# A change to a kernel

A Trainium2 kernel in Tile. Each change is traced through the code before it is run; then its result is given, and at the end why.

## The inputs

From the reference program:

~~~python
D_MODEL = 2048
BATCH = 1
SEQ = 512
DEPTH = 1
NSA_HEADS = 8
NSA_KV_GROUPS = 2
NSA_HG = NSA_HEADS // NSA_KV_GROUPS
NSA_DK = 128
NSA_WIDTH = NSA_HEADS * NSA_DK
KV_W = NSA_KV_GROUPS * NSA_DK
CMP_BLOCK = 32
CMP_STRIDE = 16
SEL_BLOCK = 64
SEL_TOPN = 16
WINDOW = 512
Q_BLOCK = 128
FORCE = 1e4
NEG = -1e30
RET_HEADS = 4
RET_DK = 256
RET_DV = 256
RET_WIDTH = RET_HEADS * RET_DV
RET_CHUNK = 128
ROPE_BASE = 10000.0
GN_EPS = 1e-6
MIX_WIDTH = NSA_WIDTH + RET_WIDTH
T5_BUCKETS = 32
T5_MAX_DIST = 128
D_FF = 4 * D_MODEL
NORM_EPS = 1e-6
IN_SIZES = [NSA_WIDTH, 6 * KV_W, 3 * NSA_HEADS, RET_HEADS * RET_DK, RET_HEADS * RET_DK, RET_WIDTH, RET_WIDTH]
D_IN = sum(IN_SIZES)
IN_OFFSETS = np.cumsum(IN_SIZES)[:-1].tolist()
kernel_name = "hymba_nsa_retention_sandwich_block"
_drawn_inputs = setup_inputs
def setup_inputs(seed: int = 0) -> dict:
    key = jax.random.key(seed)
    ks = jax.random.split(key, 20)
    f32 = jnp.float32
    def nrm(k, shape, scale):
        return jax.random.normal(k, shape, f32) * scale
    def gain(k):
        return 1.0 + nrm(k, (DEPTH, D_MODEL), 0.05)
    LDK = CMP_BLOCK * NSA_DK
    return {
        "x": nrm(ks[0], (BATCH, SEQ, D_MODEL), 1.0),
        "norm_mix_pre": gain(ks[1]),
        "w_in": nrm(ks[2], (DEPTH, D_MODEL, D_IN), D_MODEL ** -0.5),
        "cmp_pe_k": nrm(ks[3], (DEPTH, CMP_BLOCK, NSA_DK), 0.1),
        "cmp_w1_k": nrm(ks[4], (DEPTH, LDK, NSA_DK), LDK ** -0.5),
        "cmp_b1_k": nrm(ks[5], (DEPTH, NSA_DK), 0.02),
        "cmp_w2_k": nrm(ks[6], (DEPTH, NSA_DK, NSA_DK), NSA_DK ** -0.5),
        "cmp_pe_v": nrm(ks[7], (DEPTH, CMP_BLOCK, NSA_DK), 0.1),
        "cmp_w1_v": nrm(ks[8], (DEPTH, LDK, NSA_DK), LDK ** -0.5),
        "cmp_b1_v": nrm(ks[9], (DEPTH, NSA_DK), 0.02),
        "cmp_w2_v": nrm(ks[10], (DEPTH, NSA_DK, NSA_DK), NSA_DK ** -0.5),
        "t5_bias": nrm(ks[11], (T5_BUCKETS, NSA_HEADS), 0.2),
        "w_out": nrm(ks[12], (DEPTH, MIX_WIDTH, D_MODEL), MIX_WIDTH ** -0.5),
        "norm_mix_post": gain(ks[13]),
        "norm_mlp_pre": gain(ks[14]),
        "w_up": nrm(ks[15], (DEPTH, D_MODEL, D_FF), D_MODEL ** -0.5),
        "w_down": nrm(ks[16], (DEPTH, D_FF, D_MODEL), D_FF ** -0.5),
        "norm_mlp_post": gain(ks[17]),
    }
def setup_inputs(seed=0):
    import zlib
    import numpy as np
    out = dict(_drawn_inputs(seed))
    spreads = {}
    factors = {'cmp_pe_k': 8.0, 'cmp_b1_k': 56.422, 'cmp_b1_v': 7.102}
    for name, (base, spread) in spreads.items():
        noise = np.random.default_rng([zlib.crc32(name.encode()), seed]).standard_normal(out[name].shape)
        drawn = base * np.exp(spread * noise) if base else spread * noise
        out[name] = __import__('jax').numpy.asarray(drawn.astype(out[name].dtype))
    for name, factor in factors.items():
        out[name] = (out[name] * factor).astype(out[name].dtype)
    return out
~~~

## The kernel

This version passes the check below. Parts that the changes do not touch are left out, as marked.

~~~python
from collections import deque
from contextlib import ExitStack
import numpy as np
import concourse.bass as bass
import concourse.tile as tile
from concourse import mybir
from concourse._compat import with_exitstack
F32 = mybir.dt.float32
F32R = mybir.dt.float32r
AF = mybir.ActivationFunctionType
ALU = mybir.AluOpType
AX = mybir.AxisListType.X
P = 128
S = 512
NT = S // P
DM = 2048
KT = DM // P
DFF = 4 * DM
HA, NG, DK = 8, 2, 128
HR, DR = 4, 256
NCMP, STRIDE, CBLK = 31, 16, 32
NEG = -1e30
EPS = 1e-6
KC = 2
NSLAB = KT // KC
RD = 640
LAST = 384
OFF_KV = HA * DK
OFF_GATE = OFF_KV + 6 * NG * DK
OFF_QR = OFF_GATE + 3 * HA
# ... lines 31 to 33 left out
def shape_constants():
# ... lines 35 to 45 left out
    hot = np.zeros((33, 640), f)
    for m in range(640):
        d = S - 1 - m
        hot[bucket[d] if d >= 0 else 32, m] = 1.0
    misc = np.zeros((P, P + 1), f)
    misc[:, :P] = np.eye(P, dtype=f)
    misc[:, P] = np.arange(P) >= CBLK - 1
    return {"c_rot": rot, "c_dec": dec, "c_hot": hot, "c_misc": misc}
class Side:
    def __init__(self):
        self.units, self.a, self.b = [], 0, 0
        self.ga = self.gb = None
    def add(self, a, b, ready=lambda: True, ready_b=lambda: True):
        self.units.append((a, b, ready, ready_b))
    def first(self):
        while self.a < len(self.units) and self.a <= self.b + 1:
            if self.ga is None:
                if not self.units[self.a][2]():
                    return False
                self.ga = self.units[self.a][0]()
            if next(self.ga, "end") != "end":
                return True
            self.ga, self.a = None, self.a + 1
        return False
    def second(self):
        while self.b < self.a:
            if self.gb is None:
                if not self.units[self.b][3]():
                    return False
                self.gb = self.units[self.b][1]()
            if next(self.gb, "end") != "end":
                return True
            self.gb, self.b = None, self.b + 1
        return False
    def step(self):
        b = self.second()
        return self.first() or b
    def drain(self, units=None, firsts=0):
        while self.b < (len(self.units) if units is None else units) or self.a < firsts:
# ... lines 85 to 87 left out
def block_kernel(ctx: ExitStack, tc: tile.TileContext, x, norm_mix_pre, w_in, cmp_pe_k, cmp_w1_k, cmp_b1_k,
                 cmp_w2_k, cmp_pe_v, cmp_w1_v, cmp_b1_v, cmp_w2_v, t5_bias, w_out, norm_mix_post, norm_mlp_pre,
                 w_up, w_down, norm_mlp_post, c_rot, c_dec, c_hot, c_misc, out):
# ... lines 91 to 95 left out
    keep = ctx.enter_context(tc.tile_pool(name="keep", bufs=1))
    wctx = ExitStack()
    wr = wctx.enter_context(tc.tile_pool(name="wr", bufs=3, side="right"))
    dram = ctx.enter_context(tc.tile_pool(name="dram", bufs=1, space=bass.MemoryType.DRAM))
    mmctx, pctx = ExitStack(), ExitStack()
    mm = mmctx.enter_context(tc.tile_pool(name="mm", bufs=4, space=PS))
    pp = pctx.enter_context(tc.tile_pool(name="pp", bufs=1, space=PS, side="right"))
    misc = keep.tile([P, P + 1 + NT], F32, name="misc")
    ident = misc[:, :P]
    rowok = misc[:, P:P + 1]
    mhalf = misc[:, P + 1:]
    Hh = keep.tile([P, KT, S], F32R, name="Hh")
    Hl = keep.tile([P, KT, S], F32R, name="Hl")
    g3T = keep.tile([P, KT], F32, name="g3T")
    keep.tile([P, 8], F32, name="gap_h")
    mixd = dram.tile([DM, S], F32, name="mixd")
    ud = dram.tile([7, DFF // 512, P, 512], F32, name="ud")
    def split(hi, lo, src):
        nc.scalar.copy(hi, src)
        nc.vector.tensor_sub(lo, src, hi.bitcast(F32))
    def rows_of(t):
        return slice(t * P, (t + 1) * P)
    def wide(g, c0, n):
        return bass.AP(tensor=g.tensor, offset=g.offset + c0, ap=[[0, P], [1, n]])
    def mm3(ps, ah, al, bh, bl, first, last, more=False):
        nc.tensor.matmul(ps, ah, bh, start=first, stop=False, skip_group_check=more)
        nc.tensor.matmul(ps, ah, bl, start=False, stop=False, skip_group_check=more)
        nc.tensor.matmul(ps, al, bh, start=False, stop=last, skip_group_check=more)
    def inv_root(dst, ss, tmp, n, scale):
        nc.vector.tensor_scalar(tmp, ss, scale, EPS, op0=ALU.mult, op1=ALU.add)
        nc.gpsimd.tensor_tensor(dst, tmp, mhalf[:, :n], op=ALU.pow)
    def bank(tag, bufs=1):
        return pp.tile([P, S], F32, name=tag, tag=tag, bufs=bufs)
    class Slab:
        def __init__(self, w, row, cols, pool, scale=None):
            self.w, self.row, self.cols, self.pool, self.scale = w, row, cols, pool, scale
        def fetch(self, raw=None):
            self.raw = wr.tile([P, KC, S], F32, name="raw") if raw is None else raw
            n = 0
            for c0, c in self.cols:
                nc.sync.dma_start(self.raw[:, :, n:n + c], self.w[self.row:self.row + KC * P, c0:c0 + c].rearrange(
                    "(k p) n -> p k n", p=P))
                n += c
        def load(self):
            if not hasattr(self, "raw"):
                self.fetch()
            raw, n = self.raw, sum(c for _, c in self.cols)
            pool, width = self.pool()
            if pool is wp:
                hi, lo = (pool.tile([P, SL + 64], F32R, name=name)[:, :SL].rearrange("p (k n) -> p k n", k=KC)
# ... lines 146 to 161 left out
    def feat_major(slabs, nf, done, pool=None, before=None):
        ps = []
        def step(s):
            def work():
                if before:
                    before(s)
                if s == 0:
                    ps.extend((pool or mm).tile([P, S], F32, name="mm") for _ in range(nf))
# ... lines 170 to 180 left out
    def tok_major(slabs, width, done, pool=None, A=None, before=None):
        ah, al = A or (Hh, Hl)
        ps = []
        def step(s):
            def work():
                if before:
                    before(s)
                if s == 0:
                    ps.extend((pool or mm).tile([P, S], F32, name="mm") for _ in range(NT))
                sb = slabs[s]
                for t in range(NT):
                    for kk in range(KC):
                        k = s * KC + kk
                        mm3(ps[t][:, :width], ah[:, k, rows_of(t)], al[:, k, rows_of(t)], sb.hi[:, kk, :],
                            sb.lo[:, kk, :], k == 0, k == len(slabs) * KC - 1)
                    if s == len(slabs) - 1:
                        done(t, ps[t])
                    yield
            return work
        return [([slabs[s]], step(s)) for s in range(len(slabs))]
# ... lines 201 to 216 left out
    SPLIT = (11, 21, 11, 12, 11, 22, 11)
    ORDER = (0, 2, 1, 4, 3, 5, 6)
    SL = 1024
    class Ring:
        def __init__(self, *views):
            self.views = list(views)
        def take(self):
            self.views.append(self.views.pop(0))
            return self.views[-1]
    def halved(r):
        return [r[:, :SL], r[:, SL:]]
    class Feed:
        def __init__(self, phases, halves, ahead, tight, pool, place):
            self.phases, self.free, self.ahead, self.lent = phases, halves, ahead, []
            self.tight, self.pool, self.place = tight, pool, place
            self.room = SL + (64 if pool is wp else 128)
# ... lines 233 to 241 left out
        def by_dma(self, i):
            g, prod, _ = self.phases[i]
            return prod == 3 or prod == 6 and g in self.tight
        def late_sum(self, i):
            g, prod, source = self.phases[i]
            to, by = ADD[prod]
            src = source(by)
            k = src.shape[1] // 2
            for h in range(2):
                nc.gpsimd.dma_start(self.R[g, to, h].rearrange("p (k n) -> p k n", k=k), src[:, h * k:(h + 1) * k],
                                    accum_op=ALU.add)
        def load(self, most=99):
            while most and self.loads and self.free and self.loads[0][-1] <= self.n // 2 + self.ahead:
                most -= 1
                g, q, h, source, _ = self.loads.pop(0)
                r = self.R[g, q, h] = self.free.pop(0)
                src = source(q)
                k = src.shape[1] // 2
                nc.sync.dma_start(r.rearrange("p (k n) -> p k n", k=k), src[:, h * k:(h + 1) * k])
        def low(self):
            if self.held is None:
                return
            hi, lo, src, i, s = self.held
            nc.vector.tensor_sub(lo, src, hi.bitcast(F32))
            self.ready[2 * i + s] = (hi, lo)
            self.held = None
            for q in (11, 12, 21, 22):
                if self.last.get((self.phases[i][0], q)) == i:
                    r = self.R.pop((self.phases[i][0], q, s))
                    if all(r is not o for o in self.lent):
                        self.free.append(r)
        def advance(self):
# ... lines 274 to 278 left out
            g, prod, _ = self.phases[i]
# ... lines 280 to 282 left out
            src = self.R[g, SPLIT[prod], s]
            o = self.place(g, prod, s)
            hi = self.pool.tile([P, self.room], F32R, name="whi")[:, o:o + SL]
            lo = self.pool.tile([P, self.room], F32R, name="wlo")[:, o:o + SL]
            nc.scalar.copy(hi, src)
            self.low()
            self.held = hi, lo, src, i, s
# ... lines 290 to 294 left out
        def slab(self):
# ... lines 296 to 300 left out
            return self.ready.pop(self.at - 1)
# ... lines 302 to 304 left out
        def add(self, slabs, work):
            self.todo.append((self.at + slabs, work))
# ... lines 307 to 312 left out
    side = Side()
    class Driver:
        def __init__(self):
            self.steps, self.at = [], 0
        def run(self, upto=None, ahead=2, pump=None):
            upto = len(self.steps) if upto is None else upto
            while self.at < upto:
                need, work = self.steps[self.at]
                for sb in need:
                    self.load(sb)
                self.ahead(ahead)
                self.at += 1
                for c, _ in enumerate(work()):
                    if pump:
                        pump(c)
# ... lines 328 to 330 left out
        def ahead(self, n):
            i = self.at + 1
            while n > 0 and i < len(self.steps):
                for sb in self.steps[i][0]:
# ... lines 335 to 338 left out
    drv = Driver()
    gw = wctx.enter_context(tc.tile_pool(name="gapw", bufs=1, side="right"))
    gat = gw.tile([P, NT * 3 * HA + 48], F32, name="gat")[:, :NT * 3 * HA].rearrange("p (t h) -> p t h", t=NT)
    wp = wctx.enter_context(tc.tile_pool(name="wp", bufs=3, side="right"))
    pool_a = lambda: (wp, S)
    actx, rctx, ictx, xctx = ExitStack(), ExitStack(), ExitStack(), ExitStack()
    xp = xctx.enter_context(tc.tile_pool(name="start", bufs=1))
    def x_load(t, q):
        if q == 0:
            xts[t] = xp.tile([P, DM], F32, name="xt", tag="P", bufs=2)
# ... lines 349 to 351 left out
    ones = xp.tile([1, P], F32, name="ones")
# ... lines 353 to 356 left out
    g1 = xp.tile([1, DM], F32, name="g1", tag="P", bufs=2)
# ... lines 358 to 361 left out
    gb = xp.tile([P, DM], F32, name="gb", tag="big")
    def gain(q):
        c = slice(q * 512, (q + 1) * 512)
        ps = mm.tile([P, S], F32, name="mm")
        nc.tensor.matmul(ps, ones, g1[:, c], start=True, stop=True)
        return lambda: nc.vector.tensor_copy(gb[:, c], ps)
    def transposed(h, q, t):
        pt = bank("PT", 2)
        pt4 = pt.rearrange("p (j n) -> p j n", j=4)
        for j in range(4):
            nc.tensor.transpose(pt4[:, j, :], h[:, j * P:(j + 1) * P], ident)
        split(Hh[:, 4 * q:4 * q + 4, rows_of(t)], Hl[:, 4 * q:4 * q + 4, rows_of(t)], pt4)
    def x_square(t, q):
        if q == 0:
            hx[t] = xp.tile([P, DM if t % 2 else NG * 32 + DM], F32, name="h", tag="qT" if t % 2 else "kT")
            sx[t] = xp.tile([P, 8], F32, name="st", bufs=2)
# ... lines 378 to 385 left out
    vd = dram.tile([2, P, NT, 2, NG * DK], F32R, name="vd")
    def v_done(b, vst):
        def done(t, ps):
            g = gat[:, t, :]
            if b == 0:
                nc.scalar.activation(g, ps[:, NG * DK:NG * DK + 3 * HA], AF.Exp, scale=-1.0)
            v = vst().rearrange("p (a n) -> p a n", a=2)
            split(v[:, 0, :], v[:, 1, :], ps[:, :NG * DK])
            nc.gpsimd.dma_start(vd[:, :, t, b, :].rearrange("a p n -> p a n"), v)
            if b == 0:
                nc.vector.tensor_scalar_add(g, g, 1.0)
                nc.vector.reciprocal(g, g)
                if t == 0:
                    gc = g.rearrange("p (h b) -> p h b", b=3)[:, :, 0]
                    nc.vector.tensor_scalar_mul(gc, gc, rowok)
        return done
    ectx = ExitStack()
    ep = ectx.enter_context(tc.tile_pool(name="early", bufs=NSLAB, reuse_waits="tile"))
# ... lines 404 to 409 stand in the diff
    for q in (2, 3):
        c = slice(q * 512, (q + 1) * 512)
        nc.sync.dma_start(gb[:, c], wide(norm_mix_pre, q * 512, 512))
    v0[2].fetch()
    x_load(1, 0)
    x_load(1, 1)
    for i in range(3, NSLAB):
        v0[i].fetch(wp.tile([P, SL + 64], F32, name="raw", tag="whi" if i % 2 else "wlo")[:, :SL].rearrange(
            "p (k n) -> p k n", k=KC))
        if i in (3, 4):
            x_load(1, i - 1)
    for q in range(4):
        x_square(0, q)
# ... lines 423 to 431 left out
    for n in range(4 * NT):
# ... lines 433 to 441 left out
            x_scaled(scaled // 4, scaled % 4)
            scaled += 1
        if n < 2:
            v0[2 * n + 2].load()
            v0[2 * n + 3].load()
        if q < 2 and t + 1 < NT:
            x_square(t + 1, 2 * q)
            x_square(t + 1, 2 * q + 1)
        if q == 2 and t + 2 < NT:
            for i in range(4):
                x_load(t + 2, i)
        if n == 3:
            v1[0].fetch()
# ... lines 455 to 460 stand in the diff
        next(products, None)
        if q == 0:
# ... lines 463 to 476 stand in the diff
            h, c0 = q // 10 - 1, INC[n][q % 10 - 1]
            return w_in[h * 1024:(h + 1) * 1024, c0:c0 + 256].rearrange("(k p) n -> p k n", p=P)
        return source
    iearly = [(0, 0), (1, 0), (0, 1), (1, 1), (2, 0), (0, 2), (2, 1)]
    iphases = [((n, p) if p < 2 else n, p, in_source(n)) for n, p in iearly]
    iphases += [(n, p, in_source(n)) for n in range(len(INC)) for p in ORDER if (n, p) not in iearly]
    def in_place(g, p, s):
        return 56 if isinstance(g, int) and p == 6 and s else 16
    ifeed = Feed(iphases, more, 3, [], wp, in_place)
    ilater = Later()
    IA = [tuple(H[:, 0:8, 0:256] for H in (Hh, Hl)), tuple(H[:, 8:16, 0:256] for H in (Hh, Hl)),
          (sv[0], sv[1]), (sv[2], sv[3]), (sv[4], sv[5]), (sv[6], sv[7]),
          tuple(H[:, 8:16, 256:512] for H in (Hh, Hl))]
    def in_sums():
        add, sub = nc.vector.tensor_add, nc.vector.tensor_sub
# ... lines 492 to 505 left out
        def both(p, make):
# ... lines 507 to 512 left out
            for c in range(2):
                nc.scalar.copy(his[c][0], vs[c])
# ... lines 515 to 517 left out
        vs = [ip.tile([P, SL], F32, name="db", bufs=2).rearrange("p (k n) -> p k n", k=4) for _ in range(2)]
# ... lines 519 to 523 left out
    def in_done(n, p, ps):
        z = istate.setdefault(n, {})
        ps = ps.rearrange("p (f n) -> p f n", f=2)
        def part(i, j):
            return z[j].rearrange("p (f n) -> p f n", f=2)[:, :, i * 256:(i + 1) * 256]
        def store(j):
            nc.scalar.dma_start(pd[n, j], z[j])
        if p == 0:
            z[0] = ip.tile([P, SL], F32, name="da", bufs=3)
            nc.scalar.copy(part(1, 0), ps)
        elif p == 1:
            nc.scalar.copy(part(0, 0), ps)
        elif p == 2:
            z[1] = ip.tile([P, SL], F32, name="db", bufs=2)
            nc.scalar.copy(part(0, 1), ps)
# ... lines 539 to 549 left out
    def groups():
        sets = []
        for i, (g, p, _) in enumerate(iphases):
            n = g if isinstance(g, int) else g[0]
            more = p in (1, 6)
            if more:
                ps = held_in.pop((n, p))
# ... lines 557 to 560 left out
            for s in range(2):
                hi, lo = ifeed.slab()
                if s == 0 and sets:
                    in_done(*sets.pop())
                ilater.step()
                hi, lo = (v.rearrange("p (k n) -> p k n", k=4) for v in (hi, lo))
                xh, xl = IA[p]
                for f in range(2):
                    for kk in range(4):
                        k = 4 * s + kk
                        o = ps[:, f * 256:(f + 1) * 256]
                        start, last = k == 0 and not f and not more, k == 7 and f == 1
                        mm3(o, hi[:, kk, rows_of(f)], lo[:, kk, rows_of(f)], xh[:, k, :], xl[:, k, :], start, last,
                            more)
                    yield
            sets.append((n, p, ps))
        yield
# ... lines 578 to 584 stand in the diff
    drv.run(3, pump=sums)
    ifeed.load(4)
    drv.run(len(drv.steps) - 2, pump=sums)
    raws = [wr.tile([P, KC, S], F32, name="raw").rearrange("p k n -> p (k n)") for _ in range(3)]
# ... lines 589 to 598 stand in the diff
                next_up[i].fetch()
            raws = []
        if ifeed.at == 2 * len(iphases) and not hasattr(next_up[0], "hi"):
            next_up[0].load()
    assert not raws
# ... lines 604 to 632 stand in the diff
    kT = ap.tile([P, NG * 32 + DM], F32, name="kT")
    kS = kT[:, :NG * (32 + S)].rearrange("p (g n) -> p g n", g=NG)
    kW = kT[:, NG * (32 + S):].rearrange("p (g n) -> p g n", g=NG)
    nc.vector.memset(kS[:, :, 31:32], 0.0)
    vch = ap.tile([NCMP, NG * DK], F32R, name="vch")
    vcl = ap.tile([NCMP, NG * DK], F32R, name="vcl")
    def kv_load():
# ... lines 640 to 661 stand in the diff
        yield
        hid = bank("oT")
# ... lines 664 to 678 stand in the diff
        nc.vector.tensor_mul(z[:, 1, :], z[:, 1, :], z[:, 0, :])
        nc.scalar.activation(z[:, 2, :], z[:, 1, :], AF.Exp, scale=-2.0 * float(np.sqrt(2.0 / np.pi)))
        yield
        nc.vector.tensor_scalar_add(z[:, 2, :], z[:, 2, :], 1.0)
        nc.vector.reciprocal(z[:, 2, :], z[:, 2, :])
        nc.vector.tensor_mul(z[:, 3, :], z[:, 0, :], z[:, 2, :])
        yield
        o = bank("PT", 2)
        if i == 0:
            nc.tensor.matmul(o[:, :63], w2s, z[:, 3, :], start=True, stop=True)
            for g in range(NG):
                nc.vector.tensor_copy(kS[:, g, :NCMP], o[:, g * 32:g * 32 + NCMP])
        else:
            for g in range(NG):
                nc.tensor.matmul(o[:NCMP, g * DK:(g + 1) * DK], z[:, 3, g * 32:g * 32 + NCMP], w2s,
                                 start=True, stop=True)
            split(vch, vcl, o[:NCMP, :NG * DK])
        yield
    QT, BT = {}, {}
    Vh = ap.tile([P, NT, 2, NG * DK], F32R, name="Vh")
    Vl = ap.tile([P, NT, 2, NG * DK], F32R, name="Vl")
    def k_load():
        nc.gpsimd.dma_start(kS[:, :, 32:], pd[G_K, 0].rearrange("p (g n) -> p g n", g=NG))
        nc.gpsimd.dma_start(kW, pd[G_K, 1].rearrange("p (g n) -> p g n", g=NG))
# ... lines 703 to 712 stand in the diff
        for p in range(0, P, RB):
            nc.gpsimd.dma_start(BT[g][p:p + RB], bass.AP(
                tensor=rd.tensor, offset=rd.offset + g * 4 * RB * RD + P - 1 - p,
                ap=[[RD - 1, RB], [RB * RD, 4], [1, S]]))
    def nsa_unit(g, i, pr):
        L = (i + 1) * P
        nv = 7 + 8 * i
        qs = rows_of(i)
        gs = slice(g * DK, (g + 1) * DK)
        own = {}
        def scores():
            Pt = ap.tile([P, 4, S], F32, name="Pt", tag="P", bufs=2)
            Pc = ap.tile([P, 2, 32], F32, name="Pc", bufs=2)
            st = ap.tile([P, 18], F32, name="nst", bufs=2)
            own.update(Pt=Pt, Pc=Pc)
            negm, sums, sc = (st[:, 6 * a:6 * a + 6] for a in range(3))
            c0 = 415 - 128 * i
            def compressed(hh, src):
                nc.vector.scalar_tensor_tensor(Pc[:, hh, :nv], src, scale,
                                               BT[g][:, 2 * pr + hh, c0:c0 + 16 * (nv - 1) + 1:16],
                                               op0=ALU.mult, op1=ALU.add)
            def score(b, hh):
                h = 2 * pr + hh
                sps = bank("S")
                c = 32 if b == 0 and i < NT - 1 else 0
                k = kW[:, g, :L] if b else kS[:, g, 32 - c:32 + L]
                nc.tensor.matmul(sps[:, :c + L], QT[g][:, h, qs], k, start=True, stop=True)
# ... lines 740 to 743 left out
            if i == NT - 1:
                cps = bank("S")
                for hh in range(2):
                    nc.tensor.matmul(cps[:, hh * 32:hh * 32 + nv], QT[g][:, 2 * pr + hh, qs], kS[:, g, :nv],
                                     start=True, stop=True)
                for hh in range(2):
                    compressed(hh, cps[:, hh * 32:hh * 32 + nv])
                yield
            for b in range(2):
                for hh in range(2):
                    score(b, hh)
                    if b and hh == 0:
                        nc.vector.tensor_reduce(negm[:, 0:2], Pc[:, :, :nv], axis=AX, op=ALU.max, negate=True)
                        nc.vector.tensor_reduce(negm[:, 2:4], Pt[:, 0:2, :L], axis=AX, op=ALU.max, negate=True)
                    if b == 0 or hh == 0:
# ... lines 759 to 765 stand in the diff
                dst = Pc[:, e, :nv] if e < 2 else Pt[:, e - 2, :L]
                nc.scalar.activation(dst, dst, AF.Exp, bias=negm[:, e:e + 1], scale=1.0, accum_out=sums[:, e:e + 1])
            yield
            def scaled():
                nc.vector.reciprocal(sums, sums)
                h0 = 3 * (4 * g + 2 * pr)
                nc.vector.tensor_mul(sc.rearrange("p (b h) -> p b h", h=2), sums.rearrange("p (b h) -> p b h", h=2),
                                     gat[:, i, h0:h0 + 6].rearrange("p (h b) -> p b h", b=3))
                for e in (2, 3, 4, 5, 0, 1):
                    dst = Pc[:, e, :nv] if e < 2 else Pt[:, e - 2, :L]
                    nc.vector.tensor_scalar_mul(dst, dst, sc[:, e:e + 1])
            own["scaled"] = scaled
        def mix():
# ... lines 779 to 781 left out
            oT = bank("oT")
            held = {}
            for j in range(i + 4):
                if j >= 2:
                    ph, pl = held[j - 2]
                    if j - 2 <= i:
                        for b in range(2):
                            bs = slice(b * 256, (b + 1) * 256)
                            mm3(oT[:, :256], Vh[:, j - 2, b, gs], Vl[:, j - 2, b, gs], ph[:, bs], pl[:, bs],
                                j == 2 and b == 0, False)
                    else:
                        mm3(oT[:, :256], vch[:nv, gs], vcl[:nv, gs], ph[:nv, :256], pl[:nv, :256], False, True)
                if j <= i + 1:
                    pt = bank("PT", 2)
                    ph = ap.tile([P, 512], F32R, name="ph", bufs=2)
                    pl = ap.tile([P, 512], F32R, name="pl", bufs=2)
                    if j <= i:
                        for e in range(4):
                            nc.tensor.transpose(pt[:, e * P:(e + 1) * P], Pt[:, e, rows_of(j)], ident)
                        split(ph, pl, pt)
                    else:
                        for hh in range(2):
                            nc.tensor.transpose(pt[:nv, hh * P:(hh + 1) * P], Pc[:, hh, :nv], ident)
                        split(ph[:nv, :256], pl[:nv, :256], pt[:nv, :256])
                    held[j] = (ph, pl)
                yield
            os_ = ap.tile([P, 2, P], F32, name="os")
            nc.scalar.copy(os_, oT[:, :256].rearrange("p (h q) -> p h q", h=2))
            hr = (4 * g + 2 * pr) * DK
            nc.scalar.dma_start(mixd[hr:hr + 2 * DK, qs].rearrange("(h p) q -> p h q", p=P), os_)
        return scores, mix
    RT = {}
    def qk_done(h):
        def done(f, ps):
            if f == 0:
                RT["qk", h] = rp.tile([P, 4, S], F32, name="QK")
            nc.scalar.copy(RT["qk", h][:, f, :], ps)
        return done
    def vg_done(h):
        def done(t, ps):
# ... lines 822 to 824 left out
            nc.scalar.copy(RT["v", h][:, t, :], ps[:, :DR])
            nc.scalar.copy(RT["g", h][:, t, :], ps[:, DR:])
        return done
    AT0 = [0, 512, 896, 1152]
    def ret_unit(h):
        def scores():
# ... lines 831 to 848 left out
            for j in range(NT):
                n = S - j * P
                sps = bank("S")
# ... lines 852 to 856 left out
        def outs():
# ... lines 858 to 864 left out
            def place(i, n):
                pt = bank("PT", 2)
                for d in range(2):
                    nc.tensor.transpose(pt[:, rows_of(d)], n[:, rows_of(d)], ident)
                pt2 = pt[:, :256].rearrange("p (h q) -> p h q", h=2)
                if h == HR - 1:
                    split(Hh[:, KT - 2:, rows_of(i)], Hl[:, KT - 2:, rows_of(i)], pt2)
                    return
                os_ = rp.tile([P, 2, P], F32, name="ros")
                nc.scalar.copy(os_, pt2)
                r0 = HA * DK + h * DR
# ... lines 876 to 879 left out
            for i in range(NT):
                o = bank("oT")
# ... lines 882 to 893 left out
                yield
                if i + 1 < NT:
                    gate(i + 1)
                held = (i, n)
                yield
            yield
            place(*held)
            yield
        return scores, outs
    def proj(cols, done, tok=False):
        sl = next_up if cols[0][0] == OFF_QR else slabs_of(w_in, cols, pool_a)
        n = sum(c for _, c in cols)
        drv.steps += tok_major(sl, n, done) if tok else feat_major(sl, n // P, done)
# ... lines 907 to 923 stand in the diff
    for u in range(8):
        if u == 4:
            side.add(*ret_unit(0), after(2), after(3))
        side.add(*nsa_unit(0, u // 2, u % 2))
# ... lines 928 to 940 stand in the diff
    actx.close()
    fp = ctx.enter_context(tc.tile_pool(name="ffn", bufs=1, reuse_waits="tile"))
    Y = fp.tile([P, NT, DM], F32, name="Y")
    st = [fp.tile([P, 16], F32, name=f"st{t}") for t in range(NT)]
    mx = ExitStack()
    mxp = mx.enter_context(tc.tile_pool(name="mix", bufs=3, reuse_waits="tile"))
    def mix_fetch(s):
        raw = mxp.tile([P, KC, S], F32, name="mraw")
        nc.scalar.dma_start(raw, mixd[s * KC * P:(s + 1) * KC * P, :].rearrange("(k p) n -> p k n", p=P))
        return raw
    def mix_load(s):
        split(Hh[:, s * KC:(s + 1) * KC, :], Hl[:, s * KC:(s + 1) * KC, :], mraw[s])
    def mix_done(n, c0, width):
        def done(t, ps):
            if t == 0:
                done.g = fp.tile([P, 416], F32, name="g2", tag="g")
                nc.gpsimd.dma_start(done.g[:, :width], wide(norm_mix_post, c0, width))
            jk = fp.tile([P, S], F32, name="jk", tag="jk")
            nc.scalar.activation(jk[:, :width], ps[:, :width], AF.Square, accum_out=st[t][:, n:n + 1])
            nc.vector.tensor_mul(Y[:, t, c0:c0 + width], ps[:, :width], done.g[:, :width])
        return done
    NB = 4
    WB = (DM - LAST) // NB
    for n in range(NB):
# ... lines 965 to 979 stand in the diff
    mp = mctx.enter_context(tc.tile_pool(name="mid", bufs=1, reuse_waits="tile"))
    gr = rsctx.enter_context(tc.tile_pool(name="gapr", bufs=1))
    gr.tile([P, 40], F32, name="gap_r")
    rs = rsctx.enter_context(tc.tile_pool(name="res", bufs=NSLAB, reuse_waits="tile"))
    pool_r = lambda: (rs, LAST)
# ... lines 985 to 991 stand in the diff
    rw = ctx.enter_context(tc.tile_pool(name="raws", bufs=1, side="right", reuse_waits="tile"))
    low1, xrow, low0 = (rw.tile([P, 2048], F32, name=n) for n in ("low1", "xrow", "low0"))
    hp = ctx.enter_context(tc.tile_pool(name="hilo", bufs=3, side="right", reuse_waits="tile"))
    xh = mp.tile([P, 2048], F32, name="xh")
    Y4 = Y.rearrange("p t (k n) -> p k t n", n=P)
    Yf = Y.rearrange("p t n -> p (t n)")
    Hhf, Hlf = (H.rearrange("p k n -> p (k n)") for H in (Hh, Hl))
    later = Later()
    xt = [xrow[:, c:c + 512] for c in range(0, 2048, 512)]
    def x_fetch(t, q):
        if t < NT:
            nc.sync.dma_start(xt[q], x[rows_of(t), q * 512:(q + 1) * 512])
# ... lines 1004 to 1021 left out
    def x1_out(t):
# ... lines 1023 to 1034 left out
        for q in range(4):
            pt = ptp.tile([P, S], F32, name="PT")
            pt4 = pt.rearrange("p (j n) -> p j n", j=4)
            for j in range(4):
                nc.tensor.transpose(pt4[:, j, :], h[q][:, j * P:(j + 1) * P], ident)
            ks = slice(4 * q, 4 * q + 4)
            if t >= 2 and q % 2:
                for j in range(4):
                    k = 4 * q + j
                    nc.scalar.activation(Y4[:, k, t, :], pt4[:, j, :], AF.Copy, scale=g3T[:, k:k + 1])
            else:
                nc.vector.tensor_tensor(Y4[:, ks, t, :], pt4, g3T[:, ks, None].to_broadcast([P, 4, P]), op=ALU.mult)
# ... lines 1047 to 1051 left out
    def x1_sums(pair):
        a11, a12, a21, a22 = (Y[:, t, c:c + 1024] for t in (pair, 2 + pair) for c in (0, 1024))
        held = []
        def rest():
            for hi, lo, src in held:
                nc.vector.tensor_sub(lo, src, hi.bitcast(F32))
            held.clear()
        for dst, a, b, op, to in ((a22, a21, a22, ALU.subtract, 2), (a21, a11, a21, ALU.subtract, 3),
# ... lines 1060 to 1063 left out
            nc.vector.tensor_tensor(dst, a, b, op=op)
            src = dst.rearrange("p (k n) -> p k n", k=8)
            nc.scalar.copy(hi, src)
            rest()
            held.append((hi, lo, src))
# ... lines 1069 to 1072 left out
    def beside(mainly, every, work):
        work = iter(work)
        for c, _ in enumerate(mainly):
            if c % every == every - 1:
                next(work, None)
        for _ in work:
# ... lines 1079 to 1084 left out
    NBLK = DFF // 512
# ... lines 1086 to 1091 left out
    NPRO = 4
    early = [(b + n, p) for b in range(0, NPRO, 2) for p in (0, 1) for n in (0, 1)] + [(NPRO, 0)]
    blocks = [b for i in range(NPRO) for b in (i, NPRO + i)] + list(range(2 * NPRO, NBLK))
    phases = [((b, p), p, up_source(b)) for b, p in early]
    phases += [(b, p, up_source(b)) for b in blocks for p in ((1, 2, 5, 4, 3, 6) if b <= NPRO else ORDER)
# ... lines 1097 to 1099 left out
    def dn_source(c, nb):
        def source(q):
            h, j = q // 10 - 1, q % 10 - 1
            r0, c0 = h * 4096 + c * 512, nb * 1024 + j * 512
            return w_down[r0:r0 + 512, c0:c0 + 512].rearrange("(k p) n -> p k n", p=P)
# ... lines 1105 to 1109 left out
    state = [{} for _ in range(NBLK)]
    class Banks:
# ... lines 1112 to 1116 left out
        def take(self, g, p):
            group = g if not isinstance(g, int) and g[0] == "down" else g if isinstance(g, int) else g[0]
            if self.chained(g, p) and p in (1, 6):
                self.now = self.held.pop((group, p))
                self.free.append(self.now[0])
                return self.now[1], True
            pool = self.free.pop(0)
# ... lines 1124 to 1135 left out
    def up_done(b, p, ps):
        z, v2 = state[b], lambda v: v.rearrange("p (f n) -> p f n", f=2)
        ps = ps[:, :, :256]
# ... lines 1139 to 1142 left out
        if p == 0:
            z["p0"] = fp.tile([P, S], F32, name="p0", tag="jk") if b == NPRO else tmp.take()
            nc.scalar.copy(v2(z["p0"]), ps)
# ... lines 1146 to 1154 left out
        elif p == 2:
# ... lines 1156 to 1162 left out
            nc.scalar.copy(v2(z["v"]), ps)
        elif p == 5 and b <= NPRO:
            z["c12"] = tmp.take()
            nc.scalar.copy(v2(z["c12"]), ps)
# ... lines 1167 to 1185 left out
        else:
# ... lines 1187 to 1189 left out
            def sums():
# ... lines 1191 to 1197 left out
            later.add(2, sums)
    sets = []
    def up(n0, n1, xa):
        for i in range(n0, n1):
            g, p, _ = phases[i]
            b = g if isinstance(g, int) else g[0]
            ps, more = banks.take(g, p)
            for s in range(2):
                hi, lo = feed.slab()
                if s == 0 and sets:
                    up_done(*sets.pop())
# ... lines 1209 to 1218 left out
    def primed():
        for _ in range(3):
# ... lines 1221 to 1237 left out
    sxp = sctx.enter_context(tc.tile_pool(name="sums", bufs=1, reuse_waits="tile"))
# ... lines 1239 to 1242 left out
    feed.lent = [prp.tile([P, SL], F32, name=f"pre{i}") for i in range(6)]
# ... lines 1244 to 1248 left out
        assert not any(r is o for r in feed.R.values() for o in feed.lent)
# ... lines 1250 to 1268 left out
    for n, _ in enumerate(up(0, len(early), XA)):
# ... lines 1270 to 1273 left out
    for _ in work:
# ... lines 1275 to 1277 left out
    for _ in up(len(early), last, XA):
        pass
    ua = [tuple(H[:, c:c + SL] for H in (Hhf, Hlf)) for c in range(16, 16 + 7 * SL, SL)]
    stage, stage0 = Ring(*(Y[:, t, c:c + SL] for t in (1, 3) for c in (0, SL))), Ring(xh[:, :SL], xh[:, SL:])
    def u_operand(c, p):
        r = (stage if c else stage0).take()
        nc.sync.dma_start(r.rearrange("p (b n) -> p b n", b=2), ud[p, 2 * c:2 * c + 2].rearrange("b p n -> p b n"))
        later.add(3, lambda: nc.scalar.copy(ua[p][0], r))
# ... lines 1286 to 1290 left out
    def spare():
        if vec or slow:
            (vec or slow).pop(0)()
    def flush(*lists):
        for todo in lists:
            while todo:
                todo.pop(0)()
# ... lines 1298 to 1300 left out
    def gained(nb, q, v, ts):
        g = g4[:, None, cols(nb, q % 10 - 1)]
        nc.vector.tensor_tensor(v[:, ts], v[:, ts], g.to_broadcast([P, ts.stop - ts.start, S]), op=ALU.mult)
# ... lines 1304 to 1332 left out
    def dn_done(c, nb, p, ps):
        e = E[nb]
        if c == 0:
            nc.scalar.copy(e[p], ps)
# ... lines 1337 to 1340 left out
        add, sub = nc.vector.tensor_add, nc.vector.tensor_sub
# ... lines 1342 to 1358 left out
        elif p == 3:
            while len(vec) > 1:
                vec.pop(0)()
# ... lines 1362 to 1392 left out
    def down():
        for i, (g, p, _) in enumerate(phases[nup:]):
            _, c, nb = g
# ... lines 1396 to 1399 left out
            for s in range(2):
                while len(slabs) <= (1 if final else s):
                    slabs.append([v.rearrange("p (k n) -> p k n", k=2) for v in feed.slab()])
                if s == 0 and sets2:
                    dn_done(*sets2.pop())
                if s == 0 and i == 0:
                    up_done(*sets.pop())
# ... lines 1407 to 1426 left out
        dn_done(*sets2.pop())
    for n, _ in enumerate(up(last, nup, XA)):
# ... lines 1429 to 1432 left out
    pairs = [[accp.tile([P, 2 * SL], F32, name=f"two{i}") for i in range(2)],
             [xh, accp.tile([P, 2 * SL], F32, name="two2")]]
    E = []
    for nb in range(2):
        e = {p: accp.tile([P, SL], F32, name=f"acc{nb}{p}") for p in (0, 3, 4)}
# ... lines 1438 to 1442 left out
_INS = ['x', 'norm_mix_pre', 'w_in', 'cmp_pe_k', 'cmp_w1_k', 'cmp_b1_k', 'cmp_w2_k', 'cmp_pe_v', 'cmp_w1_v',
        'cmp_b1_v', 'cmp_w2_v', 't5_bias', 'w_out', 'norm_mix_post', 'norm_mlp_pre', 'w_up', 'w_down',
# ... lines 1445 to 1460 left out
~~~

## The check

Each version is built for the chip and then run in the instruction-level simulator with its race detector on. The run must end, and the outputs must be finite and agree with the reference within bounds. A version can fail by a data race, a semaphore race, a deadlock, NaN or inf, wrong values, a read of memory that it has not written, or a refusal by the build. The simulator fills memory that was never written with NaN and refuses most reads of bytes that still belong to an earlier tile. Tile gives a tile its slot at its first write; tiles of one tag take their slots in the order in which the code first writes them, while other ready work may be reordered; a deadlock over slots is found when the kernel is built.

## Change 1, to the kernel above

~~~diff
--- before.py
+++ after.py
@@ -404,6 +404,22 @@
     v0 = slabs_of(w_in, [(OFF_KV + 768, NG * DK), (OFF_GATE, 3 * HA)], lambda: (ep, NG * DK + 3 * HA))
     first = tok_outer(v0, NG * DK + 3 * HA, v_done(0, lambda: xp.tile([P, S], F32R, name='vst')))
     v1 = slabs_of(w_in, [(OFF_KV + 1280, 256)], pool_a)
+    hot = xp.tile([33, 640], F32, name="hot")
+    tbl = xp.tile([33, HA], F32, name="tbl")
+    nc.vector.memset(tbl[32:33, :], NEG)
+    g3r = xp.tile([KT, P], F32, name="g3r")
+    RB = 16
+    rd = dram.tile([HA, RB, RD], F32, name="rd")
+    def bias_table():
+        rsb = xp.tile([HA, 640], F32, name="rsb")
+        for c0, n, b in ((0, 512, "S"), (512, 128, "oT")):
+            ps = bank(b)
+            nc.tensor.matmul(ps[:HA, :n], tbl, hot[:, c0:c0 + n], start=True, stop=True)
+            nc.vector.tensor_copy(rsb[:, c0:c0 + n], ps[:HA, :n])
+        nc.gpsimd.dma_start(rd, rsb[:, None, :].to_broadcast([HA, RB, RD]))
+        pt = bank("PT", 2)
+        nc.tensor.transpose(pt[:, :KT], g3r, ident[:KT, :KT])
+        nc.vector.tensor_copy(g3T, pt[:, :KT])
     gains = [gain(q) for q in range(2)]
     v0[0].fetch()
     v0[1].fetch()
@@ -455,6 +471,10 @@
             v1[1].fetch()
         if n == 8:
             v1[2].fetch()
+        if n == 9:
+            for dst, src in ((hot, c_hot), (tbl[0:32, :], t5_bias),
+                             (g3r, norm_mlp_pre.rearrange("o (k p) -> (o k) p", p=P))):
+                nc.gpsimd.dma_start(dst, src)
         if n in (7, 11):
             v1[n // 11].load()
         next(products, None)
@@ -463,14 +483,15 @@
             products = first[t][1]()
     for _ in products:
         pass
+    bias_table()
     ectx.close()
     xctx.close()
     ip = ictx.enter_context(tc.tile_pool(name="groups", bufs=1, reuse_waits="tile"))
     ip.tile([P, 32], F32, name="gap_i")
     sv = [ip.tile([P, 8, 2 * P], F32R, name=f"sv{i}") for i in range(8)]
     more = [ip.tile([P, SL], F32, name=f"half{i}") for i in range(5)]
-    INC = [(OFF_KV, OFF_KV + 256), (OFF_KV + 512, OFF_KV + 1024), (0, 256), (512, 768)]
-    G_KV, G_K, G_Q0, G_Q1 = range(4)
+    INC = [(OFF_KV, OFF_KV + 256), (OFF_KV + 512, OFF_KV + 1024), (0, 256)]
+    G_KV, G_K, G_Q0 = range(3)
     pd = dram.tile([len(INC), 2, P, SL], F32, name="pd")
     def in_source(n):
         def source(q):
@@ -578,7 +599,13 @@
         in_done(*sets.pop())
         for _ in range(3):
             ilater.step()
-    drv.steps += tok_major(v1, 256, v_done(1, lambda: ip.tile([P, SL], F32R, name="vst", tag="da", bufs=3)[:, :S]))
+    vsts = []
+    def vst():
+        if not vsts:
+            v = ip.tile([P, SL], F32R, name="vst", tag="da", bufs=3)
+            vsts.extend((v[:, :S], v[:, S:]))
+        return vsts.pop(0)
+    drv.steps += tok_major(v1, 256, v_done(1, vst))
     work = in_sums()
     sums = lambda c: next(work, None) if c % 2 else None
     drv.run(2, pump=sums)
@@ -589,10 +616,11 @@
     ifeed.free += raws
     for _ in range(3):
         ifeed.advance()
-    drv.run(pump=sums)
+    drv.run(len(drv.steps) - 1, pump=sums)
+    drv.run()
     next_up = slabs_of(w_in, [(OFF_QR, DR), (OFF_KR, DR)], pool_a)
     for n, _ in enumerate(groups()):
-        if n % 2:
+        if n % 2 or n % 8 == 0:
             next(work, None)
         if raws and not ifeed.loads and all(any(r is f for f in ifeed.free) for r in raws):
             for i in range(3):
@@ -604,29 +632,8 @@
     ictx.close()
     ap = actx.enter_context(tc.tile_pool(name="att", bufs=1, reuse_waits="tile"))
     rp = rctx.enter_context(tc.tile_pool(name="ret", bufs=1, side="right", reuse_waits="tile"))
-    hot = ap.tile([33, 640], F32, name="hot", tag="P", bufs=2)
-    nc.gpsimd.dma_start(hot, c_hot)
-    tbl = ap.tile([33, HA], F32, name="tbl")
-    nc.vector.memset(tbl[32:33, :], NEG)
-    nc.gpsimd.dma_start(tbl[0:32, :], t5_bias)
-    g3r = ap.tile([KT, P], F32, name="g3r")
-    nc.gpsimd.dma_start(g3r, norm_mlp_pre.rearrange("o (k p) -> (o k) p", p=P))
     rot = rp.tile([P, 2, S], F32, name="rot")
     nc.gpsimd.dma_start(rot, c_rot)
-    RB = 16
-    rd = dram.tile([HA, RB, RD], F32, name="rd")
-    def bias_table():
-        rsb = ap.tile([HA, 640], F32, name="rsb", tag="P", bufs=2)
-        for c0, n in ((0, 512), (512, 128)):
-            ps = bank("S")
-            nc.tensor.matmul(ps[:HA, :n], tbl, hot[:, c0:c0 + n], start=True, stop=True)
-            nc.vector.tensor_copy(rsb[:, c0:c0 + n], ps[:HA, :n])
-            yield
-        nc.gpsimd.dma_start(rd, rsb[:, None, :].to_broadcast([HA, RB, RD]))
-        pt = bank("PT", 2)
-        nc.tensor.transpose(pt[:, :KT], g3r, ident[:KT, :KT])
-        nc.vector.tensor_copy(g3T, pt[:, :KT])
-        yield
     def nothing():
         return iter(())
     KV = {}
@@ -640,22 +647,24 @@
         for j in range(2):
             KV[j] = ap.tile([P, NG * S + CBLK], F32, name="KV", tag="P", bufs=2)
             nc.gpsimd.dma_start(KV[j][:, :NG * S], pd[G_KV, j])
-    def compress(i):
+    CP = {}
+    def compress_load(i):
         pe, w1, b1, w2 = ((cmp_pe_k, cmp_w1_k, cmp_b1_k, cmp_w2_k), (cmp_pe_v, cmp_w1_v, cmp_b1_v, cmp_w2_v))[i]
-        if not i:
-            kv_load()
-        kv = KV[i]
         pes = ap.tile([P, S], F32, name="pes", tag="ph", bufs=2)[:CBLK, :DK]
-        nc.sync.dma_start(pes, pe[0])
-        b1s = ap.tile([DK, 2], F32, name="b1s")
-        nc.sync.dma_start(b1s[:, 0:1], b1.rearrange("o n -> n o"))
+        nc.gpsimd.dma_start(pes, pe[0])
+        b1s = ap.tile([DK, 2], F32, name="b1s", bufs=2)
+        nc.gpsimd.dma_start(b1s[:, 0:1], b1.rearrange("o n -> n o"))
         w2s = ap.tile([P, S], F32, name="w2s", tag="pl", bufs=2)[:DK, :DK]
-        nc.sync.dma_start(w2s, w2[0])
+        nc.gpsimd.dma_start(w2s, w2[0])
         w1s = [ap.tile([P, 16, DK], F32, name="w1s", tag=("qT", "big")[c]) for c in range(2)]
         for c in range(2):
-            nc.sync.dma_start(w1s[c], w1[0][c * 16 * P:(c + 1) * 16 * P, :].rearrange("(l p) n -> p l n", p=P))
+            nc.gpsimd.dma_start(w1s[c], w1[0][c * 16 * P:(c + 1) * 16 * P, :].rearrange("(l p) n -> p l n", p=P))
+        CP[i] = pes, b1s, w2s, w1s
+    def compress(i):
+        for _ in range(2 if i else 5):
             yield
-            yield
+        kv = KV[i]
+        pes, b1s, w2s, w1s = CP[i]
         pt = bank("PT", 2)
         nc.tensor.transpose(pt[:, :CBLK], pes, ident[:CBLK, :CBLK])
         nc.scalar.copy(kv[:, NG * S:], pt[:, :CBLK])
@@ -664,15 +673,19 @@
         for l in range(CBLK):
             nc.tensor.matmul(hid[:65, :DK], kv[:, l:l + STRIDE * 64 + 1:STRIDE], w1s[l // 16][:, l % 16, :],
                              start=l == 0, stop=l == CBLK - 1)
-            if l % 8 == 7:
+            if l % 8 == 7 and l < CBLK - 1:
                 yield
         hs = ap.tile([P, S], F32, name="hs", tag="ph", bufs=2)[:65, :DK]
         nc.scalar.copy(hs, hid[:65, :DK])
+        if not i:
+            compress_load(1)
+        else:
+            v_load()
         yield
         pt = bank("PT", 2)
         nc.tensor.transpose(pt[:, :65], hs, ident[:65, :65])
         nc.vector.tensor_add(b1s[:, 1:2], b1s[:, 0:1], pt[:, 64:65])
-        z = ap.tile([P, S], F32, name="z", tag="pl", bufs=2)[:DK, :252].rearrange("p (a n) -> p a n", a=4)
+        z = ap.tile([P, S], F32, name="z", tag="ph", bufs=2)[:DK, :252].rearrange("p (a n) -> p a n", a=4)
         nc.vector.tensor_scalar_add(z[:, 0, :], pt[:, :63], b1s[:, 1:2])
         nc.vector.tensor_mul(z[:, 1, :], z[:, 0, :], z[:, 0, :])
         nc.vector.tensor_scalar(z[:, 1, :], z[:, 1, :], 0.044715, 1.0, op0=ALU.mult, op1=ALU.add)
@@ -703,10 +716,14 @@
     def v_load():
         for a, v in enumerate((Vh, Vl)):
             nc.gpsimd.dma_start(v.rearrange("p t b n -> p (t b n)"), vd[a].rearrange("p t b n -> p (t b n)"))
-    def q_load(g):
-        QT[g] = ap.tile([P, 4, S], F32, name="qT", tag="qT")
+    def q_load():
+        QT[0] = ap.tile([P, 4, S], F32, name="qT", tag="qT")
         for j in range(2):
-            nc.gpsimd.dma_start(QT[g][:, 2 * j:2 * j + 2, :].rearrange("p f n -> p (f n)"), pd[(G_Q0, G_Q1)[g], j])
+            nc.gpsimd.dma_start(QT[0][:, 2 * j:2 * j + 2, :].rearrange("p f n -> p (f n)"), pd[G_Q0, j])
+    def q_done(f, ps):
+        if f == 0:
+            QT[1] = ap.tile([P, 4, S], F32, name="qT", tag="qT")
+        nc.scalar.copy(QT[1][:, f, :], ps)
     scale = DK ** -0.5
     def load_bias(g):
         BT[g] = ap.tile([P, 4, S], F32, name="BT", tag="big")
@@ -759,7 +776,6 @@
                         yield
             if g == 0 and i == NT - 1 and pr == 1:
                 load_bias(1)
-                q_load(1)
             nc.vector.tensor_reduce(negm[:, 4:6], Pt[:, 2:4, :L], axis=AX, op=ALU.max, negate=True)
             yield
             for e in range(6):
@@ -907,17 +923,19 @@
     for h in range(HR):
         proj([(OFF_QR + h * DR, DR), (OFF_KR + h * DR, DR)], qk_done(h))
         proj([(OFF_VR + h * DR, DR), (OFF_GR + h * DR, DR)], vg_done(h), tok=True)
+        if h == 1:
+            proj([(512, 512)], q_done)
     B = NSLAB
     two = lambda c: side.step() if c % 2 else None
     three = lambda c: side.step() if c else None
     every = lambda c: side.step()
     after = lambda n: (lambda: drv.at > n * B)
     def loads():
+        k_load()
         load_bias(0)
-        q_load(0)
+        q_load()
         for _ in range(6):
             yield
-    side.add(bias_table, nothing)
     side.add(lambda: compress(0), nothing)
     side.add(lambda: compress(1), nothing)
     side.add(loads, nothing)
@@ -928,13 +946,13 @@
     side.add(*ret_unit(1), after(4), after(5))
     for u in range(8):
         if u == 4:
-            side.add(*ret_unit(2), after(6), after(7))
-        side.add(*nsa_unit(1, u // 2, u % 2))
-    side.add(*ret_unit(3), after(8))
-    k_load()
-    v_load()
-    for blocks, units, firsts, pump in ((2, 0, 0, every), (3, 0, 0, three), (4, 8, 9, three), (5, 9, 0, three),
-                                        (6, 13, 14, three), (7, 14, 0, three), (8, 23, 23, every)):
+            side.add(*ret_unit(2), after(7), after(8))
+        side.add(*nsa_unit(1, u // 2, u % 2), after(6))
+    side.add(*ret_unit(3), after(9))
+    kv_load()
+    compress_load(0)
+    for blocks, units, firsts, pump in ((2, 0, 0, every), (3, 0, 0, three), (4, 7, 8, three), (5, 8, 0, three),
+                                        (6, 11, 12, three), (7, 12, 13, three), (8, 13, 0, three), (9, 22, 22, three)):
         drv.run(blocks * B - 1, pump=pump)
         side.drain(units, firsts)
         drv.run(blocks * B, pump=pump)
@@ -965,15 +983,15 @@
         drv.steps += tok_major(slabs_of(w_out, [(n * WB, WB)], pool_a), WB, mix_done(n, n * WB, WB))
     mraw = {s: mix_fetch(s) for s in range(3)}
     for s in range(NSLAB):
-        drv.run(8 * B + s + 1, pump=lambda c: side.first() if c % 2 else None)
+        drv.run(9 * B + s + 1, pump=lambda c: side.first() if c % 2 else None)
         if s:
             mix_load(s - 1)
             if s + 2 < NSLAB - 1:
                 mraw[s + 2] = mix_fetch(s + 2)
     mx.close()
-    drv.run(10 * B - 1, pump=lambda c: side.second() if c % 2 else None)
+    drv.run(11 * B - 1, pump=lambda c: side.second() if c % 2 else None)
     side.drain()
-    drv.run(12 * B)
+    drv.run(13 * B)
     rctx.close()
     pctx.close()
     mctx, rsctx = ctx, ExitStack()
@@ -985,7 +1003,7 @@
     wend = slabs_of(w_out, [(NB * WB, LAST)], pool_r)
     for s in range(NSLAB):
         wend[s].load()
-        drv.run(12 * B + s + 1)
+        drv.run(13 * B + s + 1)
     wctx.close()
     ptp = ctx.enter_context(tc.tile_pool(name="ptp", bufs=2, space=PS, side="right"))
     pr0 = ctx.enter_context(tc.tile_pool(name="pr0", bufs=1, space=PS, side="right"))
~~~

### Trace

1. Hunks in order.
- `hot`, `tbl`, `g3r`, `rsb` move to pool `xp`; `bias_table` loses its yields and uses banks `S`, `oT`, `PT`.
- At `n == 9`, three GpSimd DMAs fill `hot`, `tbl[0:32]`, `g3r`.
- `bias_table()` runs before `ectx.close()`; `INC` goes from 4 groups to 3, `pd` likewise.
- `vst` hands out halves of a tag-`da` tile.
- The last `v1` step loses its pump; `groups` also pumps at `n % 8 == 0`.
- The old bias block leaves `ap`.
- `compress_load(i)` is split off onto GpSimd; `b1s` gets 2 slots.
- `compress` calls `compress_load(1)` or `v_load()` after `hs`; `z` moves from tag `pl` to `ph`.
- `q_load` fills `QT[0]` only; `q_done` fills `QT[1]` from PSUM.
- `q_load(1)` is removed.
- One projection block is added after `h == 1`; `k_load` moves into `loads`; one side unit is removed.
- The `after` numbers and the drain table change.
- The last two hunks shift the `drv.run` limits by one block.

2. Bias block: is everything written before it is read? The loop reaches `n == 9` of 16, so the DMAs precede `bias_table()`. `tbl` row 32 comes from the memset, rows 0 to 31 from `t5_bias`. The matmuls have K=33, M=8, N=512 and 128, each `start=True` in its own bank, and together fill `rsb[:, 0:640]`. VectorE evacuates; GpSimd touches only SBUF and DRAM. PSUM holds `mm` 4, `PT` 2, `S` 1, `oT` 1, which is 8 banks with no new tag. `rd` is first read in `load_bias(0)`, much later.

3. Space in the start phase. Growth is 2560 + 32 + 512 + 2560 = 5664 bytes per partition. The printed tiles give `Hh`, `Hl` 65536, `wr` 12288, `wp` 26112, `xp` about 44000, and `ep` about 35840 if its hidden tiles are `KC` × 280 pairs. With the growth that is near 186 KiB, against about 208 KiB usable in the Trainium skill's "SBUF — State Buffer". The margin is about 20 KiB.

4. `vst`. At t=0 the list is empty, so tile A is made and `A[:, :512]` returned; t=1 takes `A[:, 512:]`; t=2 and t=3 repeat this with tile B. Each half is written by `split` and then read by its own DMA into `vd[:, :, t, 1, :]`. The ranges are disjoint, and `da` is asked for two slots instead of four.

5. Pacing of `in_sums`: can `sv` be read before it is written? The unpumped step has 4 yields, so 2 calls are lost. Each phase yields 4 times. Calls from that step up to the start of phase i were 2 + 2i. They are now 3 against 4 at phase 1, 5 against 6 at phase 2, 10 against 10 at phase 4, and 13 against 12 at phase 5. Phases 0 to 4 have p of 0 or 1 and read `IA[0]`, `IA[1]`, views of `Hh`, `Hl`. The first `sv` reader is `(0, 2)` at phase 5, where the new count leads and stays ahead. The body of `in_sums`, including any use of `da`, is left out.

6. `assert not raws` with 21 phases. `slab()` for the last slab needs its `low()`, which returns halves to `free` at their last phase. The `raws` test stands before the `next_up[0].load()` test in the same trip. The lines that build `last` and `loads` are left out.

7. Slots in `compress`, in first-write order. Tag `ph`, 2 slots: `pes0`, `hs0`, `pes1`, `z0`, `hs1`, `z1`.
- `pes1` needs the slot of `pes0`, whose only reader is the first transpose, already written.
- `z0` needs the slot of `hs0`, read by `transpose(pt[:, :65], hs, ...)` just before.
- `hs1` finds `z0` and `pes1` both past their last readers; `z1` takes the other slot.

Had `z` stayed on `pl`, `w2s0` and `w2s1` would hold both slots while `z0` is needed by the matmul that frees `w2s0`; the move to `ph` removes that cycle. `b1s` has a slot per pass, so `b1s1` does not wait on `b1s0`. `w1s` of pass 1 takes `qT` and `big` after the 32 `hid` matmuls of pass 0, which need only loads, a transpose and a copy written earlier. No cycle forms.

8. Moved loads. `kv_load()` and `compress_load(0)` precede the first pump, so `KV[0]`, `KV[1]`, `CP[0]` exist. `CP[1]` is set inside unit 0, and `first()` starts unit 1 only after unit 0 ends. `v_load` falls in unit 1 and `k_load` in unit 2; their first readers are in unit 3. `kS` columns 0 to 30 come from `compress(0)`, 31 from the memset, 32 on from `k_load`. The new GpSimd transfers are plain fp32 copies without transpose, which the Trainium skill's "DMA: Bandwidth & Descriptors" allows on that queue; the largest has 128 × 16 runs of 512 bytes.

9. Step map, B=8: `v1` 0–7, qk0 8–15, vg0 16–23, qk1 24–31, vg1 32–39, q 40–47, qk2 48–55, vg2 56–63, qk3 64–71, vg3 72–79, `w_out` 80–111. Units: 0, 1 compress, 2 loads, 3–6 and 8–11 group 0, 7 ret0, 12 ret1, 13–16 and 18–21 group 1, 17 ret2, 22 ret3. `at` rises before `work()`, so `after(6)` means step 48 has begun and step 47 is fully written.

10. The drain table against the single-slot tiles.
- `(4, 7, 8)`: ret0 scores end before step 31 rewrites `QK`.
- `(5, 8, 0)`: ret0 outs end before step 39.
- `(6, 11, 12)`: the scores of unit 11, the last reader of `QT[0]`, are written before step 47, the last slab of the block whose `q_done` takes slot `qT`.
- `(7, 12, 13)` and `(8, 13, 0)` do the same for ret1 before steps 55 and 63.
- `(9, 22, 22)` runs at `at` = 71, where `after(6)`, `after(7)`, `after(8)` hold, so the drain can end.

ret3 needs `at` > 72, first true in vg3. The loop of `feat_major` that calls `done` is left out; `tok_major` calls it on the last slab.

11. Values of `QT[1]`. Columns 512 to 1023 give `n // P` = 4 tiles, f = heads 4 to 7, each [128, 512]. The old `pd[G_Q1, j]` filled `2j + f` from columns 512 + 256j + 128f, the same order. The slab is 2 × 512 = `SL` wide and `mm` has 4 slots. `Hh` is read in steps 40–47, and `mix_load` first overwrites it after step 73.

12. Tail. `9B + s + 1` runs steps 72–79. `11B - 1` stops before step 87, the first reader of `Hh[:, 14:16]`, which ret3's `place` writes by `side.drain()`. `13B + s + 1` ends at 112, the total of 14 blocks.

13. Weighing. No printed line gives a certain fault. What remains possible lies in omitted code: a slot cycle on `da` while `in_sums` lags by one call in phases 1 and 2, or the `raws` assertion. The riskiest new access is `nc.scalar.copy(QT[1][:, f, :], ps)` into the one `qT` slot. The drain entry `(6, 11, 12, three)` closes its write side, and `after(6)` closes its read side. The version is expected to pass.

Verdict before the run: it passes the check (chance of passing: 80 in 100).

### Result

The version passed the check. It also gave the right result on a Trainium2 chip.

## Why change 1 passed

A near version deadlocked:

~~~text
DeadlockException: Deadlock detected!
Tile raw_2567 (needed by I-2568, InstDMACopy from kernel.py::136) is waiting for a slot of tag 'raw' (without tag= or offset=, a tile's tag is its name) of pool 'wr' (bufs=3); all of that tag's slots are held by raw_2399, raw_2437, raw_2505.
Tile z_2384 (needed by I-2385, InstTensorScalarPtr from kernel.py::689) is waiting for a slot of tag 'pl' of pool 'att' (bufs=2); all of that tag's slots are held by w2s_2235, w2s_2369.
Tile BT_2555 (needed by I-2556, InstDMACopy from kernel.py::731) is waiting for a slot of tag 'big' of pool 'att' (bufs=1); all of that tag's slots are held by w1s_2372.
[cut]
~~~

From that version to this one:

~~~diff
--- before.py
+++ after.py
@@ -686,5 +686,5 @@
         nc.tensor.transpose(pt[:, :65], hs, ident[:65, :65])
         nc.vector.tensor_add(b1s[:, 1:2], b1s[:, 0:1], pt[:, 64:65])
-        z = ap.tile([P, S], F32, name="z", tag="pl", bufs=2)[:DK, :252].rearrange("p (a n) -> p a n", a=4)
+        z = ap.tile([P, S], F32, name="z", tag="ph", bufs=2)[:DK, :252].rearrange("p (a n) -> p a n", a=4)
         nc.vector.tensor_scalar_add(z[:, 0, :], pt[:, :63], b1s[:, 1:2])
         nc.vector.tensor_mul(z[:, 1, :], z[:, 0, :], z[:, 0, :])
~~~

The tightest place is the early `compress_load(1)`, written right after `nc.scalar.copy(hs, hid[:65, :DK])` in pass 0. The deciding rule comes from the check's statement and the message. A tile takes a slot of its tag at its first write, in code order, and holds it until its last access.

Tag `pl` has 2 slots, and both `w2s` tiles are now written before pass 0's `z`. With `z` on `pl`, `z_2384` waits on `w2s_2235` and `w2s_2369`. Pass 0's `w2s` is read only by `matmul(o[:, :63], w2s, z[:, 3, :])`, which needs that `z`. Pass 1's `w2s` needs a still later `z`. That is the cycle. The waits of `BT_2555` and `raw_2567` are likely knock-on stalls. Tile found the cycle while building, so no program existed.

Before this change `z` on `pl` was safe. Pass 1's `w2s` was loaded inside `compress(1)`, after pass 0's matmul, so one slot stayed free for `z`.

The line `z = ap.tile(..., tag="ph", bufs=2)` keeps it right. On `ph` the order is `pes`, `hs`, `pes`, `z`, `hs`, `z`. Pass 0's `z` takes the slot of `hs`, whose only reader, `transpose(pt[:, :65], hs, ...)`, needs nothing from `z`.

The trace in hindsight. The forecast was right. Step 7 decided it: it listed the `ph` order and named the `pl` cycle between the two `w2s` tiles and `z`, as the near version's message shows. Step 13 ranked the `QT[1]` copy as riskiest, but the only near failure shown is the `z` tag. Steps 3, 5, 6 and 10 rested on left-out lines: the `ep` tile shapes, the body of `in_sums`, the building of `last` and `loads`, and the `done` call in `feat_major`. The build and run settle the open doubts: the space fitted, `da` formed no slot cycle, `assert not raws` held, and `sv` was not read unwritten.

To carry over. When a prefetch for the next pass is moved ahead of the current pass's work, list each shared tag's tiles in first-write order against `bufs`. Check that every new tile finds a slot whose holder's last access does not need that tile.
